# A change to a kernel

A Trainium2 kernel in raw Bass. Each change is traced through the code before it is run; then its result is given, and at the end why.

## The inputs

From the reference program:

~~~python
D_MODEL = 1024
BATCH = 1
SEQ = 2048
DEPTH = 1
HEAD_DIM = 64
FOX_HEADS = 8
FOX_WIDTH = FOX_HEADS * HEAD_DIM
DIFF_HEADS = 4
DIFF_V_DIM = 2 * HEAD_DIM
DIFF_WIDTH = DIFF_HEADS * DIFF_V_DIM
DIFF_QK_WIDTH = DIFF_HEADS * 2 * HEAD_DIM
MIX_WIDTH = FOX_WIDTH + DIFF_WIDTH
D_FF = 4 * D_MODEL
Q_BLOCK = 128
RMS_EPS = 1e-6
FORGET_BIAS_INIT = 3.0
LAMBDA_INIT_STD = 0.1
IN_SPLITS = (FOX_WIDTH, FOX_WIDTH, FOX_WIDTH, FOX_HEADS, DIFF_QK_WIDTH, DIFF_QK_WIDTH, DIFF_WIDTH)
IN_COLS = sum(IN_SPLITS)
kernel_name = "hybrid_fox_diffattn_block"
_drawn_inputs = setup_inputs
def setup_inputs(seed: int = 0) -> dict:
    key = jax.random.key(seed)
    ks = jax.random.split(key, 16)
    f32 = jnp.float32
    def gain(k, n):
        return 1.0 + 0.02 * jax.random.normal(k, (DEPTH, n), f32)
    return {
        "x": jax.random.normal(ks[0], (BATCH, SEQ, D_MODEL), f32),
        "g_pre_mix": gain(ks[1], D_MODEL),
        "w_in": jax.random.normal(ks[2], (DEPTH, D_MODEL, IN_COLS), f32) * D_MODEL ** -0.5,
        "b_forget": FORGET_BIAS_INIT + 0.1 * jax.random.normal(ks[3], (DEPTH, FOX_HEADS), f32),
        "lambda_q1": LAMBDA_INIT_STD * jax.random.normal(ks[4], (DEPTH, HEAD_DIM), f32),
        "lambda_k1": LAMBDA_INIT_STD * jax.random.normal(ks[5], (DEPTH, HEAD_DIM), f32),
        "lambda_q2": LAMBDA_INIT_STD * jax.random.normal(ks[6], (DEPTH, HEAD_DIM), f32),
        "lambda_k2": LAMBDA_INIT_STD * jax.random.normal(ks[7], (DEPTH, HEAD_DIM), f32),
        "g_subln": gain(ks[8], DIFF_V_DIM),
        "w_out": jax.random.normal(ks[9], (DEPTH, MIX_WIDTH, D_MODEL), f32) * MIX_WIDTH ** -0.5,
        "g_post_mix": gain(ks[10], D_MODEL),
        "g_pre_mlp": gain(ks[11], D_MODEL),
        "w_up": jax.random.normal(ks[12], (DEPTH, D_MODEL, D_FF), f32) * D_MODEL ** -0.5,
        "w_down": jax.random.normal(ks[13], (DEPTH, D_FF, D_MODEL), f32) * D_FF ** -0.5,
        "g_post_mlp": gain(ks[14], D_MODEL),
    }
def setup_inputs(seed=0):
    import zlib
    import numpy as np
    out = dict(_drawn_inputs(seed))
    spreads = {}
    factors = {'b_forget': 23.312,
     'g_subln': 3.849,
     'g_post_mix': 10.567,
     'g_pre_mlp': 37.481,
     'g_post_mlp': 60.904}
    for name, (base, spread) in spreads.items():
        noise = np.random.default_rng([zlib.crc32(name.encode()), seed]).standard_normal(out[name].shape)
        drawn = base * np.exp(spread * noise) if base else spread * noise
        out[name] = __import__('jax').numpy.asarray(drawn.astype(out[name].dtype))
    for name, factor in factors.items():
        out[name] = (out[name] * factor).astype(out[name].dtype)
    return out
~~~

## The kernel

This version passes the check below. Parts that the changes do not touch are left out, as marked.

~~~python
from collections import defaultdict, namedtuple
from contextlib import ExitStack
import concourse.bass as bass
from concourse import mybir
F32 = mybir.dt.float32
F32R = mybir.dt.float32r
ALU = mybir.AluOpType
ACT = mybir.ActivationFunctionType
AX = mybir.AxisListType
P = 128
D = 1024
S = 2048
KT = D // P
RT = S // P
HD = 64
DFF = 4 * D
EPS = 1e-6
FOX_HEADS = 8
DIFF_HEADS = 4
LAM_INIT = 0.2
LOGIT_COL = 3 * FOX_HEADS * HD
FOX, DIFF = 0, 1
ROOT = D ** -0.5
MASKED = -float(2 ** 100)
def f32(ap):
    return ap.bitcast(F32)
class Room:
    def __init__(self, nc, ctx, stage):
        self.nc, self.ctx, self.stage = nc, ctx, stage
    def sb(self, name, shape, dt=F32):
        return self.ctx.enter_context(self.nc.sbuf_tensor(f"{self.stage}_{name}", shape, dt))
    def ps(self, name, shape):
        return self.ctx.enter_context(self.nc.psum_tensor(f"{self.stage}_{name}", shape, F32))
    def sem(self, name):
        return self.ctx.enter_context(self.nc.semaphore(f"{self.stage}_{name}"))
Job = namedtuple("Job", "what n rb bank out")
def projection_jobs():
    names = []
    for g in range(4):
        names += [("logit", 0, g), ("qk", 0, g), ("qk", 1, g)]
    for c in range(2, 16):
        for rb in range(4):
            names.append(("qk", c, rb))
            if (c, rb) == (4, 0):
                names.append(("carry", 0, 0))
        if c % 8 == 7:
            names += [("val", c // 8, t) for t in range(RT)]
    jobs, outs = [], 0
    for m, (what, n, rb) in enumerate(names):
        bank = m % 4 if m < 12 else m % 8
        jobs.append(Job(what, n, rb, bank, outs if what != "carry" else None))
        outs += what != "carry"
    return jobs
def weight_pieces():
    jobs = projection_jobs()
    last = {}
    for m, job in enumerate(jobs):
        last[job.what, job.n] = m
    pieces = [("qk", 0, -1), ("qk", 1, -1)]
    for half in range(2):
# ... lines 61 to 72 left out
def column_of(what, n):
    if what == "qk":
        return n * P if n < 8 else LOGIT_COL + FOX_HEADS + (n - 8) * P
# ... lines 76 to 82 stand in the diff
    XR = 3
    OR = 4
    logits = nc.dram_tensor("logits", [2, H, S], F32).ap()
    jobs = projection_jobs()
# ... lines 87 to 89 left out
    for m, job in enumerate(jobs):
        last_job[job.what, job.n] = m
    before = {}
    on_bank = {}
    for m, job in enumerate(jobs):
        before[m] = on_bank.get(job.bank)
        on_bank[job.bank] = m
    splits_after = defaultdict(list)
    for z, (_, _, m) in enumerate(pieces):
# ... lines 99 to 104 stand in the diff
        for n, part in enumerate(parts):
            sequence.append(part)
# ... lines 107 to 109 left out
    with ExitStack() as ctx:
        r = Room(nc, ctx, "pj")
        ident = r.sb("ident", [P, P])
        ss = r.sb("ss", [P, RT])
        ms = r.sb("ms", [P, RT])
# ... lines 115 to 126 stand in the diff
            xin = e_room.sb("xin", [P, XR, D])
            xn = e_room.sb("xn", [P, 2, D])
# ... lines 129 to 131 left out
            wl = e_room.sb("wl", [P, KT, 2 * H], F32R)
# ... lines 133 to 140 left out
        v_hi = r.sb("v_hi", [P, KT, 512], F32R)
        v_lo = r.sb("v_lo", [P, KT, 512], F32R)
# ... lines 143 to 151 left out
        h_hi_ready = r.sem("h_hi_ready")
        h_ready = r.sem("h_ready")
        wl_ready = r.sem("wl_ready")
        w_hi_ready = r.sem("w_hi_ready")
        w_ready = r.sem("w_ready")
# ... lines 157 to 165 stand in the diff
        gate_act = r.sem("gate_act")
        block = ctx.enter_context(nc.Block())
# ... lines 168 to 173 stand in the diff
            slot = out_sb[:, job.out % OR, :]
            if job.what == "qk":
                return slot[:, z * 512:(z + 1) * 512]
            width = 64 if job.n == FOX else P
            return slot.rearrange("p (g z c) -> p g z c", z=2, c=width)[:, :, z, :]
        def acc_view(job):
            bank = acc[:, job.bank, :]
# ... lines 181 to 185 left out
        def split_to(z):
# ... lines 187 to 189 left out
            cols = slice(n * P, (n + 1) * P)
            return v_hi[:, :, cols], v_lo[:, :, cols]
        @block.sync
        def _(sp):
# ... lines 194 to 216 left out
            for job in jobs:
                if job.what == "logit":
# ... lines 219 to 229 stand in the diff
                pool.wait_ge(ss_ready, t + 1)
                pool.tensor_tensor(ms[:, t:t + 1], ss[:, t:t + 1], eps[:, :], ALU.add).then_inc(rstd_step, 1)
                pool.wait_ge(rstd_step, 2 * t + 1)
                pool.tensor_tensor(rstd[:, t:t + 1], ms[:, t:t + 1], power[:, :], ALU.pow).then_inc(rstd_step, 1)
            def split_lo(z):
                hi, lo = split_to(z)
                pool.wait_ge(w_hi_ready, z + 1)
                pool.tensor_tensor(lo, raw[:, z % 2], f32(hi), ALU.subtract).then_inc(w_ready, 1)
# ... lines 238 to 243 left out
            pool.affine_select(out=ident[:, :], in_=ident[:, :], compare_op=ALU.not_equal, fill=1.0,
                               base=0, pattern=[[-1, P]], channel_multiplier=1).then_inc(const_ready, 1)
# ... lines 246 to 254 left out
            split_lo(0)
            scale_row(4)
# ... lines 257 to 262 stand in the diff
            pool.memset(negs[:, :], -1.0).then_inc(rows_ready, 1)
            pool.memset(zeros[:, :], 0.0).then_inc(rows_ready, 1)
# ... lines 265 to 268 left out
            pool.affine_select(out=tri[:, :], in_=ones[:, :], compare_op=ALU.is_gt, fill=0.0,
                               base=0, pattern=[[1, P]], channel_multiplier=-1).then_inc(rows_ready, 1)
            pool.wait_ge(rows_ready, 5 + D4)
            pool.affine_select(out=tri[:, :].rearrange("p (h s) -> p h s", s=SEGS),
                               in_=tri[:, :].rearrange("p (h s) -> p h s", s=SEGS), compare_op=ALU.is_ge,
                               fill=0.0, base=0, pattern=[[-SEGS, H], [0, SEGS]], channel_multiplier=1)\
# ... lines 275 to 278 left out
            for rows, k, src in ((q_rows, 1, zeros), (q_rows, 2, ones), (q_rows, 3, zeros),
                                 (k_rows, 0, negs), (k_rows, 1, zeros), (k_rows, 3, zeros)):
                pool.dma_start(segments(rows, H, H + D4, k), src[0:D4 * SEGS, :]).then_inc(rows_stored, 16)
            for rows, k, src in ((q_rows, 2, negs), (q_rows, 3, negs), (k_rows, 0, ones), (k_rows, 1, ones)):
                pool.dma_start(segments(rows, 0, H, k), src[:, :]).then_inc(rows_stored, 16)
            for piece in range(2, len(pieces)):
                if pieces[piece][0] == "val0" and pieces[piece][1] == 0:
                    for k, src, step in ((0, c_hi, GATES - 1), (1, c_lo, GATES)):
                        pool.wait_ge(gate_step, step)
# ... lines 288 to 293 stand in the diff
            def square(t):
                act.wait_ge(x_loaded[t % XR], 16 * (t // XR + 1))
# ... lines 296 to 310 left out
            def store(job):
                act.wait_ge(evacuated, jobs.index(job) + 1)
                src = f32(out_sb[:, job.out % OR, :])
# ... lines 314 to 316 left out
                elif job.what == "qk":
                    act.dma_start(qk[job.n, :, :, job.rb * 512:(job.rb + 1) * 512].rearrange("z p n -> p z n"),
                                  src.rearrange("p (z n) -> p z n", z=2)).then_inc(stored[job.out % OR], 16)
                else:
                    act.dma_start(vals[job.n, :, job.rb * P:(job.rb + 1) * P, :].rearrange("i p c -> p i c"),
                                  src.rearrange("p (i c) -> p i c", c=256)).then_inc(stored[job.out % OR], 16)
# ... lines 323 to 325 left out
            act.activation(wl[:, :, 0:H], wl_raw[:, :, :], ACT.Copy).then_inc(wl_ready, 1)
            waiting = None
# ... lines 328 to 334 stand in the diff
                        split_hi(m - 2)
                    continue
# ... lines 337 to 339 left out
                if job.out is not None:
                    if job.what != "logit":
                        act.wait_ge(multiplied, m + 1)
                        if job.out >= OR:
                            act.wait_ge(stored[job.out % OR], 16 * (job.out // OR))
                        act.activation(out_view(job, 0), acc_view(job), ACT.Copy, scale=scale_of(job))\
                            .then_inc(out_hi, 1)
                    if waiting is not None:
                        store(waiting)
                    waiting = job
# ... lines 350 to 355 stand in the diff
                for z in splits_after[m]:
                    split_hi(z)
            store(waiting)
        @block.vector
        def _(dve):
            def normalise(t):
# ... lines 362 to 364 left out
                dve.scalar_tensor_tensor(out=xn[:, t % 2, :], in0=xin[:, t % XR, :], scalar=rstd[:, t:t + 1],
                                         in1=gain[:, :], op0=ALU.mult, op1=ALU.mult).then_inc(xn_ready, 1)
# ... lines 367 to 372 left out
            for t in range(2):
                normalise(t)
# ... lines 375 to 382 stand in the diff
                if hi < KT:
                    continue
                job = jobs[m]
                if job.what == "logit":
                    dve.wait_ge(multiplied, m + 1)
                    if job.out >= OR:
                        dve.wait_ge(stored[job.out % OR], 16 * (job.out // OR))
# ... lines 390 to 419 left out
                if m == carry_job - 4:
                    dve.wait_ge(gate_act, 2)
                    link(dve.tensor_tensor(t1[:, :], t1[:, :], lw[:, :], ALU.subtract))
                    link(dve.scalar_tensor_tensor(out=t1[:, :], in0=z[:, :], scalar=0.0, in1=t1[:, :],
# ... lines 424 to 429 stand in the diff
            for what, m, lo, hi in sequence:
                if what == "flip":
                    pe.wait_ge(xn_ready, m + 1)
                    if m > 1:
                        pe.wait_ge(h_ready, m - 1)
# ... lines 435 to 439 left out
                if lo == 0:
                    if before[m] is not None:
                        pe.wait_ge(evacuated, before[m] + 1)
# ... lines 443 to 475 stand in the diff
PROB_COLUMNS = 141 * 128
PRING = 4
TRING = 3
# ... lines 479 to 485 left out
def attention_blocks():
    blocks, qb = [], 0
    for u in range(8):
        kind, i = u % 2, u // 2
        order = (0, 1, 2, 3) if kind == FOX else (1, 3, 2, 0)
        for J in order:
            for s in range(2 if kind == FOX else 1):
                blocks.append(Block(len(blocks), kind, i, J, s, u, qb))
            qb += 1
    return blocks
def attention_scores(blocks):
    scores = []
# ... lines 498 to 515 left out
    places, former, owner, at = {}, {}, [None] * (PROB_COLUMNS // P), 0
# ... lines 517 to 527 left out
    def __init__(self):
        self.steps, self.number, self.lines = [], {}, {}
    def step(self, what, arg, engine, holds, urgency, after=(), result=None, line=None):
# ... lines 531 to 533 left out
        after = [self.number[a] for a in after if a is not None]
# ... lines 535 to 540 left out
        for n, (_, _, _, _, _, _, after, ahead) in enumerate(self.steps):
# ... lines 542 to 580 left out
def attention_steps(blocks, scores, turns):
# ... lines 582 to 586 left out
    for sc in scores:
# ... lines 588 to 599 left out
    def load(what, arg, urgency, after=()):
        holds = 0.6 if what == "load_v" else 2.6
        if (what, arg) not in loaded:
# ... lines 603 to 605 left out
        held = u - (2 if p < 2 else 1)
        user, last = ("score", last_score) if what == "load_k" else ("pv", last_pv)
        load(what, (u, p), urgency, [(user, last[held, p])] if held >= 0 else ())
    def variance(b, urgency):
        before = diffs.index(b) - 1
# ... lines 611 to 617 left out
        pair = pairs[q]
# ... lines 619 to 635 left out
    for b in blocks:
        ahead, mine, fox = by_block[b.n], turns_of[b.n], b.kind == FOX
        load("load_q", q_blocks[b.qb], b.n - 2, [("score", last_q[b.qb - 2])] if b.qb >= 2 else ())
        for k, sc in enumerate(ahead):
# ... lines 640 to 704 left out
        elif b.s == 1:
            due.append(["spread", b.qb, SPREAD_LAG])
        if b is blocks[-1]:
# ... lines 708 to 714 stand in the diff
    steps = attention_steps(blocks, scores, turns)
    places, former = probability_columns(blocks)
    pairs = [[b for b in blocks if b.qb == q] for q in range(blocks[-1].qb + 1)]
# ... lines 718 to 721 left out
    for what, arg in steps:
        if what in ("turn", "var", "spread"):
# ... lines 724 to 732 left out
    for sc in scores:
# ... lines 734 to 741 left out
    def k_slot(u, p):
        return 2 * (u % 2) + p if p < 2 else 2 + p
    def k_value(u, p, fox, diff):
        return sum(fox if w % 2 == FOX else diff for w in range(u + 1) if k_slot(w, p) == k_slot(u, p))
    def q_value(b):
        return sum(64 if w.kind == FOX else 80 for w in {v.qb: v for v in blocks}.values()
# ... lines 748 to 771 stand in the diff
        corr = r.sb("corr", [P, SETS, 4, 2])
        total = r.sb("total", [P, SETS, 4, 2])
        factor = r.sb("factor", [P, SETS, 4, 2])
        row = r.sb("row", [P, 2, 4])
# ... lines 776 to 796 stand in the diff
        corrected = r.sem("corrected")
# ... lines 798 to 812 left out
        o_pow = r.sem("o_pow")
# ... lines 814 to 818 left out
        def tile1(sc):
            return probs1[:, tile_no[sc.b, sc.a] % 2, sc.lo:sc.lo + sc.width]
        def wait_mixed(eng, b, a):
# ... lines 822 to 868 stand in the diff
                    if held >= 0:
                        sp.wait_ge(p_used, max(t.n for t in turns if blocks[t.b].u == held and t.j // 4 == p) + 1)
                    sp.dma_start(f32(v_sb[:, k_slot(u, p)]),
                                 vals[u % 2, u // 2, 512 * p:512 * p + 512, :].rearrange("(t k) c -> k t c", k=P))\
                      .then_inc(v_loaded[k_slot(u, p)], 16)
                elif what == "store":
                    q, first = arg, pairs[arg][0]
                    sp.wait_ge(x_free, ring_at["spread", q] + 1)
                    sp.dma_start(mixT[first.i + (0 if first.kind == FOX else 4), :, 512 * first.J:512 * first.J + 512],
                                 o_sb[:, q % ORING, :]).then_inc(o_stored[q % ORING], 16)
            for s in range(ORING):
# ... lines 880 to 896 stand in the diff
                ins.then_inc(row_step, 1)
                pool.wait_ge(row_step, steps_done[0])
            for what, arg in steps:
                if what == "fix":
                    n, a = arg
                    low = probs[:, places[n, a]:places[n, a] + 1024]
                    first, second = (sc for sc in scores if (sc.b, sc.a) == arg and side(sc) == 0)
# ... lines 904 to 907 left out
                elif what == "mix" and arg[1] not in DVE_TILES:
# ... lines 909 to 911 left out
                    base = mix_done[arg]
# ... lines 913 to 932 left out
                elif what == "rows":
                    b, par = arg, arg.n % SETS
                    if b.kind == FOX:
# ... lines 936 to 938 left out
                        if b.qb >= 2:
                            pool.wait_ge(x_ready, ring_at["spread", b.qb - 2] + 1)
                        if last_score[b.n].parts == 2:
                            pool.wait_ge(corrected, top_no[last_score[b.n].g] + 1)
                            row_link(pool.tensor_tensor(total[:, par, :, 0], rsum[:, par, :, 0, 0],
                                                        corr[:, par, :, 0], ALU.mult))
                            row_link(pool.tensor_tensor(total[:, par, :, 0], total[:, par, :, 0],
                                                        rsum[:, par, :, 0, 1], ALU.add))
# ... lines 947 to 953 stand in the diff
                        d = diff_no[b.n]
                        sums = total[:, par, :, 0] if last_score[b.n].parts == 2 else rsum[:, par, :, 0, 0]
                        pool.wait_ge(chained, chain_done[b.n, 0])
                        if d >= 4:
                            pool.wait_ge(x_free, ring_at["var", diffs[d - 4]] + 1)
                        pool.tensor_tensor(squares[:, d % 4, :], sums, sums, ALU.mult).then_inc(squared, 1)
                elif what == "o_pow":
                    q = arg.qb
# ... lines 962 to 977 stand in the diff
                    act.wait_ge(topped, top_no[sc.g] + 1)
                    act.activation(corr[:, par, sc.a, s:s + 1], nmax[:, par, sc.a, s, 0:1], ACT.Exp, scale=-1.0,
# ... lines 980 to 1007 left out
                elif what == "o_half":
# ... lines 1009 to 1012 left out
                    act.activation(o_half[:, :], ps_o[64:P, :], ACT.Copy).then_inc(o_half_ready, 1)
                elif what == "o_sq":
                    d = diff_no[arg.n]
                    act.wait_ge(p_used, last_turn[arg.n].n + 1)
                    if d:
                        act.wait_ge(x_ready, ring_at["var", diffs[d - 1]] + 1)
# ... lines 1019 to 1039 stand in the diff
                ins.then_inc(chained, 1)
                if needed:
                    dve.wait_ge(chained, links[0])
            for what, arg in steps:
                if what == "max":
                    sc, par, s = arg, arg.b % SETS, side(arg)
                    dve.wait_ge(scored, sc.g + 1)
# ... lines 1047 to 1109 left out
                elif what == "o_var":
# ... lines 1111 to 1113 left out
                    if d:
                        dve.wait_ge(o_pow, d)
                    dve.scalar_tensor_tensor(out=var[:, :], in0=squares[:, d % 4, :], scalar=EPS,
# ... lines 1117 to 1123 stand in the diff
                seen.add(key)
                return new
            for what, arg in steps:
                if what == "score":
# ... lines 1128 to 1135 left out
                    for lo in range(sc.lo, sc.lo + sc.width, 512):
                        p = lo // 512
                        if first_use(("k", b.u, p)):
                            pe.wait_ge(k_loaded[k_slot(b.u, p)], k_value(b.u, p, 64, 80))
                        width = min(512, sc.lo + sc.width - lo)
                        chunks.append((k_slot(b.u, p), width, lo - sc.lo))
                    for slot, width, at in chunks:
# ... lines 1143 to 1149 stand in the diff
                                         k1[:, slot, sc.s, 0:width], start=False, stop=True)
                    last.then_inc(scored, 1)
# ... lines 1152 to 1188 left out
                elif what == "var":
                    at = ring_at["var", arg]
# ... lines 1191 to 1197 stand in the diff
                    q, at, first = arg, ring_at["spread", arg], pairs[arg][0]
                    if first.kind == FOX:
                        pe.wait_ge(summed, fox_no[pairs[q][1].n] + 1)
                    else:
                        pe.wait_ge(o_pow, diff_no[first.n] + 1)
                    pe.wait_ge(x_free, at - TRING + 1)
# ... lines 1204 to 1210 left out
def mix_out(nc, mixT, w_out, x, g_post_mix, g_pre_mlp, x2, h2T, rows_hi, rows_lo):
    with ExitStack() as ctx:
        r = Room(nc, ctx, "mo")
        w_hi = r.sb("w_hi", [P, KT, D], F32R)
        w_lo = r.sb("w_lo", [P, KT, D], F32R)
# ... lines 1216 to 1221 left out
        h_hi = r.sb("h_hi", [P, 2, KT, P], F32R)
        h_lo = r.sb("h_lo", [P, 2, KT, P], F32R)
        g_post = r.sb("g_post", [P, D])
        g_pre = r.sb("g_pre", [P, D])
        ident = r.sb("ident", [P, P])
# ... lines 1227 to 1230 left out
        acc = r.ps("acc", [P, 2, D])
# ... lines 1232 to 1241 left out
        multiplied = r.sem("multiplied")
# ... lines 1243 to 1247 left out
        h_hi_ready = r.sem("h_hi_ready")
        h_ready = r.sem("h_ready")
# ... lines 1250 to 1428 left out
def mlp(nc, h_hi, h_lo, h2T, w_up, w_down, x2, g_post_mlp, out):
# ... lines 1430 to 1434 left out
    RB = SW // 512
    UB = FT * RB
    YB = ST * D // 512
    XS = 4
# ... lines 1439 to 1479 left out
        stored = [r.sem(f"stored{s}") for s in range(XS)]
# ... lines 1481 to 1758 left out
def hybrid_block(nc, x, g_pre_mix, w_in, b_forget, lambda_q1, lambda_k1, lambda_q2, lambda_k2,
                 g_subln, w_out, g_post_mix, g_pre_mlp, w_up, w_down, g_post_mlp, out):
    qk = nc.dram_tensor("qk", [16, 2, P, S], F32).ap()
    vals = nc.dram_tensor("vals", [2, 4, S, 256], F32).ap()
    q_rows = nc.dram_tensor("q_rows", [4, FOX_HEADS + DIFF_HEADS, S], F32).ap()
    k_rows = nc.dram_tensor("k_rows", [4, FOX_HEADS + DIFF_HEADS, S], F32).ap()
# ... lines 1765 to 1772 stand in the diff
        rows_lo = r.sb("rows_lo", [P, KT, S // 2], F32R)
        mix_out(nc, mixT, w_out, x, g_post_mix, g_pre_mlp, x2, h2T, rows_hi, rows_lo)
# ... lines 1775 to 1792 left out
~~~

## The check

Each version is built for the chip and then run in the instruction-level simulator with its race detector on. The run must end, and the outputs must be finite and agree with the reference within bounds. A version can fail by a data race, a semaphore race, a deadlock, NaN or inf, wrong values, a read of memory that it has not written, or a refusal by the build. The simulator fills memory that was never written with NaN and refuses most reads of bytes that still belong to an earlier tile. The race detector takes semaphore waits and drains, with what follows from them, as order. Queue order serves between TensorE's matmuls and transposes, except in the row-tile case below; on another engine it does not order a compute instruction's write after an earlier compute instruction's read, whatever the distance. It also counts as data races, when nothing orders them, two engines on one PSUM bank and 32-partition quadrant, reads included; two matmuls from different row tiles of one tiling mode into one bank and quadrant; and two Pool instructions in which different Q7 cores both read or both write the same 16 partitions, the cores being counted from each operand's start partition. A wait on an engine's compute instruction covers its earlier compute instructions. Most reads of SBUF or PSUM bytes last written under another tensor's name are refused, padding included.

## Change 1, to the kernel above

~~~diff
--- before.py
+++ after.py
@@ -76,7 +76,54 @@
     if what == "val0":
         return 1024 + n * P
     return LOGIT_COL + FOX_HEADS + 1024 + n * P
-def project(nc, x, g_pre_mix, w_in, b_forget, qk, vals, q_rows, k_rows):
+class Lasting:
+    def __init__(self, nc, ctx):
+        with ExitStack() as first:
+            r = Room(nc, first, "pj")
+            self.out_sb = r.sb("out_sb", [P, 4, 1024], F32R)
+            self.h_early = r.sb("h_early", [P, 2, KT, S // 2], F32R)
+        r = Room(nc, ctx, "at")
+        self.p_hi = r.sb("p_hi", [P, 4, 512], F32R)
+        self.p_lo = r.sb("p_lo", [P, 4, 512], F32R)
+        self.q1 = r.sb("q1", [P, 2, 2, 512], F32R)
+        self.q2 = r.sb("q2", [P, 2, 2, 512], F32R)
+        self.k1 = r.sb("k1", [P, 6, 2, 512], F32R)
+        self.k2 = r.sb("k2", [P, 6, 2, 512], F32R)
+        self.ident_r = r.sb("ident_r", [P, P], F32R)
+        self.mask_q = r.sb("mask_q", [P, P], F32R)
+        self.mean = r.sb("mean", [P, 1])
+        self.half_power = r.sb("half_power", [P, 4])
+        self.inverse = r.sb("inverse", [P, 4])
+        self.lam_s = r.sb("lam_s", [P, 4])
+        self.nlam = r.sb("nlam", [P, 1])
+        self.gsub = r.sb("gsub", [P, 1])
+        self.stored = [r.sem(f"stored{s}") for s in range(4)]
+        self.rows_stored = r.sem("rows_stored")
+        self.q_loaded = [r.sem(f"q_loaded{n}") for n in range(2)]
+        self.k_loaded = [r.sem(f"k_loaded{n}") for n in range(6)]
+def load_query(sp, b, keep, qk, q_rows):
+    n, cols = b.qb % 2, slice(512 * b.J, 512 * b.J + 512)
+    src = qk[(0 if b.kind == FOX else 8) + b.i, :, :, cols].rearrange("z (s r) n -> z r s n", s=2)
+    sp.dma_start(f32(keep.q1[0:64, n]), src[0]).then_inc(keep.q_loaded[n], 16)
+    sp.dma_start(f32(keep.q1[64:P, n]), src[1]).then_inc(keep.q_loaded[n], 16)
+    sp.dma_start(f32(keep.q2[64:P, n]), src[0]).then_inc(keep.q_loaded[n], 16)
+    if b.kind == FOX:
+        sp.dma_start(f32(keep.q2[0:4, n]), q_rows[:, 2 * b.i:2 * b.i + 2, cols]).then_inc(keep.q_loaded[n], 16)
+    else:
+        for s in range(2):
+            sp.dma_start(f32(keep.q2[0:4, n, s]), q_rows[:, FOX_HEADS + b.i, cols]).then_inc(keep.q_loaded[n], 16)
+def load_keys(sp, u, p, n, keep, qk, k_rows):
+    kind, i, cols = u % 2, u // 2, slice(512 * p, 512 * p + 512)
+    src = qk[(4 if kind == FOX else 12) + i, :, :, cols].rearrange("z (s r) n -> z r s n", s=2)
+    sp.dma_start(f32(keep.k1[0:64, n]), src[0]).then_inc(keep.k_loaded[n], 16)
+    sp.dma_start(f32(keep.k1[64:P, n]), src[0]).then_inc(keep.k_loaded[n], 16)
+    sp.dma_start(f32(keep.k2[64:P, n]), src[1]).then_inc(keep.k_loaded[n], 16)
+    if kind == FOX:
+        sp.dma_start(f32(keep.k2[0:4, n]), k_rows[:, 2 * i:2 * i + 2, cols]).then_inc(keep.k_loaded[n], 16)
+    else:
+        for s in range(2):
+            sp.dma_start(f32(keep.k2[0:4, n, s]), k_rows[:, FOX_HEADS + i, cols]).then_inc(keep.k_loaded[n], 16)
+def project(nc, keep, x, g_pre_mix, w_in, b_forget, lams, g_subln, qk, vals, q_rows, k_rows):
     H, D4 = FOX_HEADS, DIFF_HEADS
     SEGS = P // H
     SEG = S // SEGS
@@ -99,6 +146,10 @@
         splits_after[m].append(z)
     hi_no = {m: sum(1 for job in jobs[:m + 1] if job.what in ("qk", "val")) for m in range(len(jobs))}
     carry_job = next(m for m, job in enumerate(jobs) if job.what == "carry")
+    early_done = next(m for m, job in enumerate(jobs) if job.what == "val" and job.n == DIFF and job.rb == RT // 2 - 1)
+    blocks = attention_blocks()
+    early_queries = [next(b for b in blocks if b.qb == q) for q in range(2)]
+    out_sb, stored, rows_stored = keep.out_sb, keep.stored, keep.rows_stored
     sequence = [("flip", t, 0, 0) for t in range(4)]
     for g in range(4):
         parts = [("job", 3 * g, 0, KT)] + [("job", 3 * g + n, lo, lo + 4) for n in (1, 2) for lo in (0, 4)]
@@ -115,12 +166,11 @@
         rstd = r.sb("rstd", [P, RT])
         power = r.sb("power", [P, 1])
         eps = r.sb("eps", [P, 1])
-        h_hi = r.sb("h_hi", [P, KT, S], F32R)
-        h_lo = r.sb("h_lo", [P, KT, S], F32R)
+        h_late = r.sb("h_late", [P, 2, KT, S // 2], F32R)
         raw = r.sb("raw", [P, 2, KT, P])
         w_hi = r.sb("w_hi", [P, 2, KT, P], F32R)
         w_lo = r.sb("w_lo", [P, 2, KT, P], F32R)
-        out_sb = r.sb("out_sb", [P, OR, 1024], F32R)
+        lam_in = r.sb("lam_in", [P, 4, HD])
         acc = r.ps("acc", [P, 8, 512])
         with ExitStack() as early:
             e_room = Room(nc, early, "pje")
@@ -157,9 +207,12 @@
         multiplied = r.sem("multiplied")
         out_hi = r.sem("out_hi")
         evacuated = r.sem("evacuated")
-        stored = [r.sem(f"stored{s}") for s in range(OR)]
         rows_ready = r.sem("rows_ready")
-        rows_stored = r.sem("rows_stored")
+        const_loaded = r.sem("const_loaded")
+        const_pool = r.sem("const_pool")
+        const_dve = r.sem("const_dve")
+        const_act = r.sem("const_act")
+        cleared = r.sem("cleared")
         b_loaded = r.sem("b_loaded")
         z_loaded = r.sem("z_loaded")
         gate_step = r.sem("gate_step")
@@ -168,6 +221,10 @@
         w_v = w_in.rearrange("o (t p) c -> p (o t) c", p=P)
         ROWS = 16 * 16
         GATES = 13
+        def held(z, row, rows):
+            half = keep.h_early if row < S // 2 else h_late
+            at = row % (S // 2)
+            return half[:, z, :, at:at + rows]
         def pair(t):
             return acc[:, 4 + 2 * (t % 2):6 + 2 * (t % 2), :].rearrange("p b (k r) -> p (b k) r", r=P)
         def out_view(job, z):
@@ -219,11 +276,22 @@
                     sp.wait_ge(stored[job.out % OR], 16 * (job.out // OR + 1))
             for n, dst in enumerate((z, z2)):
                 sp.dma_start(dst[:, :], logits[n].rearrange("h (s j) -> (h s) j", j=SEG)).then_inc(z_loaded, 16)
+            for n, v in enumerate(lams):
+                sp.dma_start(lam_in[:, n, :], v[0:1, :].to_broadcast([P, HD])).then_inc(const_loaded, 16)
+            sp.dma_start(keep.gsub[:, :], g_subln.rearrange("o d -> d o")).then_inc(const_loaded, 16)
             for piece in range(4, len(pieces)):
                 load_piece(piece)
-            for s in range(OR):
-                sp.wait_ge(stored[s], 16 * sum(1 for job in jobs if job.out is not None and job.out % OR == s))
+            for job in jobs:
+                if job.what == "qk" and job.n in (0, 4):
+                    sp.wait_ge(stored[job.out % OR], 16 * (job.out // OR + 1))
             sp.wait_ge(rows_stored, ROWS)
+            sp.wait_ge(multiplied, early_done + 1)
+            sp.wait_ge(cleared, 1)
+            load_query(sp, early_queries[0], keep, qk, q_rows)
+            sp.wait_ge(cleared, 2)
+            load_keys(sp, 0, 0, 0, keep, qk, k_rows)
+            load_query(sp, early_queries[1], keep, qk, q_rows)
+            load_keys(sp, 0, 1, 1, keep, qk, k_rows)
         @block.gpsimd
         def _(pool):
             def scale_row(t):
@@ -257,6 +325,15 @@
             split_lo(1)
             for t in range(5, RT):
                 scale_row(t)
+            for t in (keep.ident_r, keep.mask_q):
+                pool.memset(f32(t[:, :]), 0.0).then_inc(const_pool, 1)
+            pool.memset(keep.mean[:, :], 1.0 / P).then_inc(const_pool, 1)
+            pool.memset(keep.half_power[:, :], -0.5).then_inc(const_pool, 1)
+            pool.memset(keep.inverse[:, :], -1.0).then_inc(const_pool, 1)
+            pool.wait_ge(const_pool, 2)
+            for t, op, fill in ((keep.ident_r, ALU.not_equal, 1.0), (keep.mask_q, ALU.is_ge, MASKED)):
+                pool.affine_select(out=t[:, :], in_=f32(t[:, :]), compare_op=op, fill=fill,
+                                   base=0, pattern=[[-1, P]], channel_multiplier=1).then_inc(const_pool, 1)
             pool.iota(pos[:, :], pattern=[[1, SEG]], base=0, channel_multiplier=SEG,
                       allow_small_or_imprecise_dtypes=True).then_inc(rows_ready, 1)
             pool.memset(ones[:, :], 1.0).then_inc(rows_ready, 1)
@@ -288,6 +365,9 @@
                         pool.dma_start(segments(q_rows, 0, H, k), f32(src[:, :])).then_inc(rows_stored, 16)
                         pool.dma_start(segments(k_rows, 0, H, k + 2), f32(src[:, :])).then_inc(rows_stored, 16)
                 split_lo(piece)
+            pool.wait_ge(multiplied, early_done + 1)
+            pool.memset(f32(keep.q2[0:64, :, :, :]), 0.0).then_inc(cleared, 1)
+            pool.memset(f32(keep.k2[0:64, :, :, :]), 0.0).then_inc(cleared, 1)
         @block.scalar
         def _(act):
             act.preload_act_table_set("natural_log_exp_and_others")
@@ -328,7 +408,7 @@
             for what, m, lo, hi in sequence:
                 if what == "flip":
                     act.wait_ge(flipped, m + 1)
-                    act.activation(h_hi[:, :, bass.ts(m, P)], pair(m), ACT.Copy).then_inc(h_hi_ready, 1)
+                    act.activation(held(0, m * P, P), pair(m), ACT.Copy).then_inc(h_hi_ready, 1)
                     if m + 3 < RT:
                         square(m + 3)
                     if m in (2, 3):
@@ -350,6 +430,9 @@
                 if m == carry_job - 7:
                     act.wait_ge(gate_step, 3)
                     act.activation(e[:, :], az[:, :], ACT.Exp, scale=-1.0).then_inc(gate_act, 1)
+                if m == carry_job + 4:
+                    act.wait_ge(const_dve, 2)
+                    act.activation(keep.lam_s[:, 2:4], keep.lam_s[:, 0:2], ACT.Exp).then_inc(const_act, 1)
                 if m == carry_job - 5:
                     act.wait_ge(gate_step, 4)
                     act.activation(lw[:, :], w[:, :], ACT.Ln).then_inc(gate_act, 1)
@@ -375,8 +458,8 @@
             for what, m, lo, hi in sequence:
                 if what == "flip":
                     dve.wait_ge(h_hi_ready, m + 1)
-                    dve.tensor_tensor(h_lo[:, :, bass.ts(m, P)], pair(m), f32(h_hi[:, :, bass.ts(m, P)]),
-                                      ALU.subtract).then_inc(h_ready, 1)
+                    dve.tensor_tensor(held(1, m * P, P), pair(m), f32(held(0, m * P, P)), ALU.subtract)\
+                       .then_inc(h_ready, 1)
                     if m + 2 < RT:
                         normalise(m + 2)
                     continue
@@ -424,6 +507,23 @@
                                                   op0=ALU.min, op1=ALU.add))
                     dve.wait_ge(rows_ready, 6 + D4)
                     link(dve.tensor_tensor_scan(c[:, :], t1[:, :], zeros[:, :], 0.0, ALU.add, ALU.add))
+                if m == carry_job + 2:
+                    dve.wait_ge(const_pool, 7)
+                    dve.wait_ge(const_loaded, 80)
+                    lam_v = lam_in[:, :, :].rearrange("p (a b) d -> p a b d", b=2)
+                    dve.tensor_tensor(lam_v[:, :, 0, :], lam_v[:, :, 0, :], lam_v[:, :, 1, :], ALU.mult)\
+                       .then_inc(const_dve, 1)
+                    dve.wait_ge(const_dve, 1)
+                    dve.tensor_reduce(keep.lam_s[:, 0:2], lam_v[:, :, 0, :], AX.X, ALU.add).then_inc(const_dve, 1)
+                if m == carry_job + 6:
+                    dve.wait_ge(const_act, 1)
+                    dve.tensor_tensor(keep.nlam[:, :], keep.lam_s[:, 3:4], keep.lam_s[:, 2:3], ALU.subtract)\
+                       .then_inc(const_dve, 1)
+                    dve.wait_ge(const_dve, 3)
+                    dve.tensor_scalar(keep.nlam[:, :], keep.nlam[:, :], LAM_INIT, None, ALU.subtract)\
+                       .then_inc(const_dve, 1)
+                    dve.tensor_scalar(keep.gsub[:, :], keep.gsub[:, :], 1.0 - LAM_INIT, None, ALU.mult)\
+                       .then_inc(const_dve, 1)
         @block.tensor
         def _(pe):
             pe.wait_ge(const_ready, 4)
@@ -443,33 +543,32 @@
                     elif m >= 12:
                         pe.wait_ge(h_ready, RT)
                 if job.what == "logit":
-                    rows = slice(job.rb * 512, (job.rb + 1) * 512)
+                    h_hi, h_lo = (held(z, job.rb * 512, 512) for z in range(2))
                     pe.wait_ge(wl_ready, 2)
                     pe.wait_ge(h_ready, 4 * job.rb + 4)
                     for k in range(KT):
-                        pe.matmul(acc[0:2 * H, job.bank, :], wl[:, k, :], h_hi[:, k, rows], start=(k == 0),
-                                  stop=False)
-                        last = pe.matmul(acc[0:2 * H, job.bank, :], wl[:, k, :], h_lo[:, k, rows],
+                        pe.matmul(acc[0:2 * H, job.bank, :], wl[:, k, :], h_hi[:, k], start=(k == 0), stop=False)
+                        last = pe.matmul(acc[0:2 * H, job.bank, :], wl[:, k, :], h_lo[:, k],
                                          start=False, stop=(k == KT - 1))
                 elif job.what == "carry":
                     pe.wait_ge(gate_step, GATES - 3)
                     last = pe.matmul(acc[:, job.bank, 0:1], tri[:, :], c[:, SEG - 1:SEG], start=True, stop=True)
                 elif job.what == "qk":
-                    rows = slice(job.rb * 512, (job.rb + 1) * 512)
+                    h_hi, h_lo = (held(z, job.rb * 512, 512) for z in range(2))
                     s = job.n % 2
                     pe.wait_ge(w_ready, piece_at["qk", job.n] + 1)
                     for k in range(lo, hi):
-                        pe.matmul(acc[:, job.bank, :], w_hi[:, s, k], h_hi[:, k, rows], start=(k == 0), stop=False)
-                        pe.matmul(acc[:, job.bank, :], w_hi[:, s, k], h_lo[:, k, rows], start=False, stop=False)
-                        last = pe.matmul(acc[:, job.bank, :], w_lo[:, s, k], h_hi[:, k, rows],
+                        pe.matmul(acc[:, job.bank, :], w_hi[:, s, k], h_hi[:, k], start=(k == 0), stop=False)
+                        pe.matmul(acc[:, job.bank, :], w_hi[:, s, k], h_lo[:, k], start=False, stop=False)
+                        last = pe.matmul(acc[:, job.bank, :], w_lo[:, s, k], h_hi[:, k],
                                          start=False, stop=(k == KT - 1))
                 else:
-                    rows = bass.ts(job.rb, P)
+                    h_hi, h_lo = (held(z, job.rb * P, P) for z in range(2))
                     pe.wait_ge(w_ready, piece_at[f"val{job.n}", 3] + 1)
                     for k in range(KT):
-                        pe.matmul(acc[:, job.bank, :], h_hi[:, k, rows], v_hi[:, k, :], start=(k == 0), stop=False)
-                        pe.matmul(acc[:, job.bank, :], h_lo[:, k, rows], v_hi[:, k, :], start=False, stop=False)
-                        last = pe.matmul(acc[:, job.bank, :], h_hi[:, k, rows], v_lo[:, k, :],
+                        pe.matmul(acc[:, job.bank, :], h_hi[:, k], v_hi[:, k, :], start=(k == 0), stop=False)
+                        pe.matmul(acc[:, job.bank, :], h_lo[:, k], v_hi[:, k, :], start=False, stop=False)
+                        last = pe.matmul(acc[:, job.bank, :], h_hi[:, k], v_lo[:, k, :],
                                          start=False, stop=(k == KT - 1))
                 if hi == KT:
                     last.then_inc(multiplied, 1)
@@ -708,7 +807,7 @@
             while due:
                 advance(end, True)
     return walk.order()
-def attend(nc, qk, vals, q_rows, k_rows, lams, g_subln, mixT):
+def attend(nc, keep, qk, vals, q_rows, k_rows, mixT):
     blocks = attention_blocks()
     scores = attention_scores(blocks)
     turns = attention_turns(blocks)
@@ -748,24 +847,16 @@
                    if w.qb <= b.qb and w.qb % 2 == b.qb % 2)
     with ExitStack() as ctx:
         r = Room(nc, ctx, "at")
-        k1 = r.sb("k1", [P, 6, 2, 512], F32R)
-        k2 = r.sb("k2", [P, 6, 2, 512], F32R)
-        q1 = r.sb("q1", [P, 2, 2, 512], F32R)
-        q2 = r.sb("q2", [P, 2, 2, 512], F32R)
+        k1, k2, q1, q2, p_hi, p_lo = keep.k1, keep.k2, keep.q1, keep.q2, keep.p_hi, keep.p_lo
+        k_loaded, q_loaded = keep.k_loaded, keep.q_loaded
+        ident_r, nlam, gsub = keep.ident_r, keep.nlam, keep.gsub
+        ident = f32(ident_r[:, :])
         v_sb = r.sb("v_sb", [P, 6, 4, 256], F32R)
         probs = r.sb("probs", [P, PROB_COLUMNS])
         probs1 = r.sb("probs1", [P, 2, S])
-        p_hi = r.sb("p_hi", [P, PRING, 512], F32R)
-        p_lo = r.sb("p_lo", [P, PRING, 512], F32R)
         o_sb = r.sb("o_sb", [P, ORING, 512])
         o_half = r.sb("o_half", [64, 512])
         o_sq = r.sb("o_sq", [P, 512])
-        ident_r = r.sb("ident_r", [P, P], F32R)
-        ident = f32(ident_r[:, :])
-        mask_q = r.sb("mask_q", [P, P], F32R)
-        mean = r.sb("mean", [P, 1])
-        half_power = r.sb("half_power", [P, 4])
-        inverse = r.sb("inverse", [P, 4])
         nmax = r.sb("nmax", [P, SETS, 4, 2, 2])
         rsum = r.sb("rsum", [P, SETS, 4, 2, 2])
         top = r.sb("top", [P, SETS, 4, 2])
@@ -776,21 +867,10 @@
         wide = r.sb("wide", [P, 2, 4, 2, 64])
         squares = r.sb("squares", [P, 4, 4])
         var = r.sb("var", [P, 4])
-        lam_s = r.sb("lam_s", [P, 4])
-        nlam = r.sb("nlam", [P, 1])
-        gsub = r.sb("gsub", [P, 1])
-        made = o_sq[:, 0:2 * P].rearrange("p (a n) -> p a n", n=P)
-        lam_in = o_sq[:, 2 * P:4 * P].rearrange("p (a d) -> p a d", d=HD)
         ps_s = r.ps("ps_s", [P, 2, 1024])
         ps_t = r.ps("ps_t", [P, TRING, 512])
         ps_o = r.ps("ps_o", [P, 512])
-        const_loaded = r.sem("const_loaded")
-        const_pool = r.sem("const_pool")
-        const_dve = r.sem("const_dve")
-        const_act = r.sem("const_act")
-        k_loaded = [r.sem(f"k_loaded{n}") for n in range(6)]
         v_loaded = [r.sem(f"v_loaded{n}") for n in range(6)]
-        q_loaded = [r.sem(f"q_loaded{n}") for n in range(2)]
         scored = r.sem("scored")
         maxed = r.sem("maxed")
         topped = r.sem("topped")
@@ -822,47 +902,26 @@
             eng.wait_ge(mixed_dve if a in DVE_TILES else mixed, mix_done[b, a])
         def side(sc):
             return 0 if blocks[sc.b].kind == FOX else sc.s
+        outs = sum(1 for job in projection_jobs() if job.out is not None)
+        def wait_projected(eng):
+            for s in range(4):
+                eng.wait_ge(keep.stored[s], 16 * ((outs + 3 - s) // 4))
         @block.sync
         def _(sp):
+            wait_projected(sp)
             for what, arg in steps:
                 if what == "load_k":
                     u, p = arg
-                    kind, i, n = u % 2, u // 2, k_slot(u, p)
                     held = u - (2 if p < 2 else 1)
                     if held >= 0:
                         sp.wait_ge(scored, max(sc.g for sc in scores if blocks[sc.b].u == held
                                                and sc.lo < 512 * (p + 1) and sc.lo + sc.width > 512 * p) + 1)
-                    else:
-                        sp.wait_ge(const_pool, 2)
-                    cols = slice(512 * p, 512 * p + 512)
-                    src = qk[(4 if kind == FOX else 12) + i, :, :, cols].rearrange("z (s r) n -> z r s n", s=2)
-                    sp.dma_start(f32(k1[0:64, n]), src[0]).then_inc(k_loaded[n], 16)
-                    sp.dma_start(f32(k1[64:P, n]), src[0]).then_inc(k_loaded[n], 16)
-                    sp.dma_start(f32(k2[64:P, n]), src[1]).then_inc(k_loaded[n], 16)
-                    if kind == FOX:
-                        sp.dma_start(f32(k2[0:4, n]), k_rows[:, 2 * i:2 * i + 2, cols]).then_inc(k_loaded[n], 16)
-                    else:
-                        for s in range(2):
-                            sp.dma_start(f32(k2[0:4, n, s]), k_rows[:, FOX_HEADS + i, cols])\
-                              .then_inc(k_loaded[n], 16)
+                    if u or p >= 2:
+                        load_keys(sp, u, p, k_slot(u, p), keep, qk, k_rows)
                 elif what == "load_q":
-                    b, n = arg, arg.qb % 2
-                    if b.qb >= 2:
-                        sp.wait_ge(scored, max(sc.g for sc in scores if blocks[sc.b].qb == b.qb - 2) + 1)
-                    else:
-                        sp.wait_ge(const_pool, 1)
-                    cols = slice(512 * b.J, 512 * b.J + 512)
-                    src = qk[(0 if b.kind == FOX else 8) + b.i, :, :, cols].rearrange("z (s r) n -> z r s n", s=2)
-                    sp.dma_start(f32(q1[0:64, n]), src[0]).then_inc(q_loaded[n], 16)
-                    sp.dma_start(f32(q1[64:P, n]), src[1]).then_inc(q_loaded[n], 16)
-                    sp.dma_start(f32(q2[64:P, n]), src[0]).then_inc(q_loaded[n], 16)
-                    if b.kind == FOX:
-                        sp.dma_start(f32(q2[0:4, n]), q_rows[:, 2 * b.i:2 * b.i + 2, cols])\
-                          .then_inc(q_loaded[n], 16)
-                    else:
-                        for s in range(2):
-                            sp.dma_start(f32(q2[0:4, n, s]), q_rows[:, FOX_HEADS + b.i, cols])\
-                              .then_inc(q_loaded[n], 16)
+                    if arg.qb >= 2:
+                        sp.wait_ge(scored, max(sc.g for sc in scores if blocks[sc.b].qb == arg.qb - 2) + 1)
+                        load_query(sp, arg, keep, qk, q_rows)
                 elif what == "load_v":
                     u, p = arg
                     held = u - (2 if p < 2 else 1)
@@ -880,17 +939,6 @@
                 sp.wait_ge(o_stored[s], 16 * ((len(pairs) + ORING - 1 - s) // ORING))
         @block.gpsimd
         def _(pool):
-            pool.memset(f32(q2[0:64, :, :, :]), 0.0).then_inc(const_pool, 1)
-            pool.memset(f32(k2[0:64, :, :, :]), 0.0).then_inc(const_pool, 1)
-            pool.memset(made[:, :, :], 0.0).then_inc(const_pool, 1)
-            pool.memset(mean[:, :], 1.0 / P).then_inc(const_pool, 1)
-            pool.memset(half_power[:, :], -0.5).then_inc(const_pool, 1)
-            pool.memset(inverse[:, :], -1.0).then_inc(const_pool, 1)
-            pool.wait_ge(const_pool, 6)
-            pool.affine_select(out=made[:, 0, :], in_=made[:, 0, :], compare_op=ALU.not_equal, fill=1.0,
-                               base=0, pattern=[[-1, P]], channel_multiplier=1).then_inc(const_pool, 1)
-            pool.affine_select(out=made[:, 1, :], in_=made[:, 1, :], compare_op=ALU.is_ge, fill=MASKED,
-                               base=0, pattern=[[-1, P]], channel_multiplier=1).then_inc(const_pool, 1)
             steps_done = [0]
             def row_link(ins):
                 steps_done[0] += 1
@@ -947,7 +995,7 @@
                             sums = total[:, par, :, 0]
                         else:
                             sums = rsum[:, par, :, 0, 0]
-                        row_link(pool.tensor_tensor(row[:, b.qb % 2, :], sums, inverse[:, :], ALU.pow))
+                        row_link(pool.tensor_tensor(row[:, b.qb % 2, :], sums, keep.inverse[:, :], ALU.pow))
                         pool.tensor_copy(wide[:, b.qb % 2, :, b.s, :],
                                          row[:, b.qb % 2, :].unsqueeze(2).to_broadcast([P, 4, 64])).then_inc(summed, 1)
                     else:
@@ -962,16 +1010,10 @@
                     pool.wait_ge(x_free, ring_at["var", arg] + 1)
                     if q >= 2:
                         pool.wait_ge(x_ready, ring_at["spread", q - 2] + 1)
-                    pool.tensor_tensor(row[:, q % 2, :], var[:, :], half_power[:, :], ALU.pow).then_inc(o_pow, 1)
+                    pool.tensor_tensor(row[:, q % 2, :], var[:, :], keep.half_power[:, :], ALU.pow).then_inc(o_pow, 1)
         @block.scalar
         def _(act):
-            for n, v in enumerate(lams):
-                act.wait_ge(const_pool, 3)
-                act.dma_start(lam_in[:, n, :], v[0:1, :].to_broadcast([P, HD])).then_inc(const_loaded, 16)
-            act.dma_start(gsub[:, :], g_subln.rearrange("o d -> d o")).then_inc(const_loaded, 16)
-            act.preload_act_table_set("natural_log_exp_and_others")
-            act.wait_ge(const_dve, 4)
-            act.activation(lam_s[:, 2:4], lam_s[:, 0:2], ACT.Exp).then_inc(const_act, 1)
+            wait_projected(act)
             for what, arg in steps:
                 if what == "corr":
                     sc, par, s = arg, arg.b % SETS, side(arg)
@@ -1019,21 +1061,6 @@
                     act.activation(o_sq[:, :], ps_o[:, :], ACT.Square).then_inc(o_squared, 1)
         @block.vector
         def _(dve):
-            dve.wait_ge(const_pool, 8)
-            for n, t in enumerate((ident_r, mask_q)):
-                dve.tensor_copy(t[:, :], made[:, n, :]).then_inc(const_dve, 1)
-            dve.wait_ge(const_loaded, 80)
-            lam_v = lam_in[:, :, :].rearrange("p (a b) d -> p a b d", b=2)
-            dve.tensor_tensor(lam_v[:, :, 0, :], lam_v[:, :, 0, :], lam_v[:, :, 1, :], ALU.mult)\
-               .then_inc(const_dve, 1)
-            dve.wait_ge(const_dve, 3)
-            dve.tensor_reduce(lam_s[:, 0:2], lam_v[:, :, 0, :], AX.X, ALU.add).then_inc(const_dve, 1)
-            dve.wait_ge(const_act, 1)
-            dve.tensor_tensor(nlam[:, :], lam_s[:, 3:4], lam_s[:, 2:3], ALU.subtract).then_inc(const_dve, 1)
-            dve.wait_ge(const_dve, 5)
-            dve.tensor_scalar(nlam[:, :], nlam[:, :], LAM_INIT, None, ALU.subtract).then_inc(const_dve, 1)
-            dve.tensor_scalar(gsub[:, :], gsub[:, :], 1.0 - LAM_INIT, None, ALU.mult).then_inc(const_dve, 1)
-            dve.wait_ge(const_dve, 7)
             links = [0]
             def link(ins, needed=True):
                 links[0] += 1
@@ -1117,7 +1144,6 @@
                                              in1=ps_t[:, at % TRING, 0:4], op0=ALU.mult, op1=ALU.add).then_inc(x_free, 1)
         @block.tensor
         def _(pe):
-            pe.wait_ge(const_dve, 2)
             seen = set()
             def first_use(key):
                 new = key not in seen
@@ -1143,7 +1169,7 @@
                         pe.matmul(ps_s[:, sc.g % 2, at:at + width], q2[:, n, sc.s, q], k2[:, slot, sc.s, 0:width],
                                   start=True, stop=False)
                     if sc.part == sc.parts - 1:
-                        pe.matmul(ps_s[:, sc.g % 2, sc.width - P:sc.width], ident_r[:, :], mask_q[:, :],
+                        pe.matmul(ps_s[:, sc.g % 2, sc.width - P:sc.width], ident_r[:, :], keep.mask_q[:, :],
                                   start=False, stop=False)
                     for slot, width, at in chunks:
                         last = pe.matmul(ps_s[:, sc.g % 2, at:at + width], q1[:, n, sc.s, q],
@@ -1191,7 +1217,7 @@
                     pe.wait_ge(o_squared, diff_no[arg.n] + 1)
                     pe.wait_ge(x_free, at - TRING + 1)
                     for a in range(4):
-                        last = pe.matmul(ps_t[:, at % TRING, a:a + 1], o_sq[:, a * P:(a + 1) * P], mean[:, :],
+                        last = pe.matmul(ps_t[:, at % TRING, a:a + 1], o_sq[:, a * P:(a + 1) * P], keep.mean[:, :],
                                          start=True, stop=True)
                     last.then_inc(x_ready, 1)
                 elif what == "spread":
@@ -1765,8 +1791,11 @@
     mixT = nc.dram_tensor("mixT", [KT, P, S], F32).ap()
     x2 = nc.dram_tensor("x2", [S, D], F32).ap()
     h2T = nc.dram_tensor("h2T", [2, KT, P, S // 2], F32).ap()
-    project(nc, x, g_pre_mix, w_in, b_forget, qk, vals, q_rows, k_rows)
-    attend(nc, qk, vals, q_rows, k_rows, (lambda_q1, lambda_k1, lambda_q2, lambda_k2), g_subln, mixT)
+    with ExitStack() as ctx:
+        keep = Lasting(nc, ctx)
+        project(nc, keep, x, g_pre_mix, w_in, b_forget, (lambda_q1, lambda_k1, lambda_q2, lambda_k2), g_subln,
+                qk, vals, q_rows, k_rows)
+        attend(nc, keep, qk, vals, q_rows, k_rows, mixT)
     with ExitStack() as ctx:
         r = Room(nc, ctx, "h2")
         rows_hi = r.sb("rows_hi", [P, KT, S // 2], F32R)
~~~

### Trace

1. Hunks in order.
 - `Lasting`: opens `out_sb` (16 KiB) and `h_early` (64 KiB), releases them, then opens `p_hi`, `p_lo`, `q1`, `q2`, `k1`, `k2`, small constants, and semaphores `stored`, `rows_stored`, `q_loaded`, `k_loaded`. `load_query` and `load_keys` become functions.
 - `project` setup: `early_done`, `early_queries`; `h_late` and `lam_in`; five new semaphores; `held`.
 - SP: loads constants, then waits and prefetches two queries and two key pieces.
 - Pool: builds constants early, clears `q2`, `k2` at the end.
 - ACT and DVE: `held` views; the lambda chain at `carry_job + 2`, `+4`, `+6`.
 - PE: operands through `held`.
 - `attend`: uses `keep`, drops local constants and their waits, adds `wait_projected` on SP and ACT, and skips the prefetched loads.
 - Caller: one `ExitStack` around both stages.

2. Overlay bytes per partition. `p_hi` and `p_lo` are 4*512*4 = 8192 each, 16384 together, which is `out_sb` (4*1024*4). `q1`, `q2` are 8192 each, `k1`, `k2` 24576 each, 65536 together, which is `h_early` (2*8*1024*4). So with allocation as a stack `ident_r` starts at 81920, past both old tensors. Constants written in mid projection do not touch live `h_early`.

3. Is there space? In `attend` the same tensors exist as before, only the order differs, so its total does not move. In `project` 128 KiB of h plus 16 KiB of `out_sb` becomes 80 + 64 KiB, plus roughly 2 KiB of constants and `lam_in`. Some allocations are left out, so the total cannot be formed; the growth is small.

4. `held` by hand. Logit rb=0: row 0, `h_early`, columns 0:512. rb=1: row 512, columns 512:1024. rb=2: row 1024, `h_late`, at 0. Flip m=7: row 896, columns 896:1024; m=15: `h_late` 896:1024. No view crosses the halves. `h_hi[:, k]` is [P, 512] or [P, 128], the former operand shape.

5. When is `h_early` dead? Its readers are qk jobs with rb 0 and 1, and value jobs with rb 0..7. The last chunk c=15 precedes the DIFF values, whose rb=7 job is `early_done`; later jobs, rb 8..15, read `h_late`. Each job gives one increment at `hi == KT`, so `multiplied >= early_done + 1` covers the job. PE matmuls complete in order. The ACT writes and DVE reads of this half sit before `h_ready`, for which PE waited. Both Pool, before its memsets, and SP, before its DMAs, take the wait.

6. Could a row DMA into `q2[0:4]` race the memset of `q2[0:64]`? SP has `sp.wait_ge(cleared, 1)` before the query and `cleared, 2` before keys. Pool instructions complete in turn on `cleared`, both memsets start at partition 0. Later loads of slots 2..5 are issued by SP after those waits as well. Partitions 4..63 hold zeros written under `q2`/`k2`, 64..127 and 0..3 come by DMA, so the whole stationary read is written under the right name.

7. Prefetch sources. `blocks` for u=0 are FOX, i=0, J=0,1,2,3, so qb 0 and 1 are J=0 and 1 and read `qk[0]`; keys read `qk[4]`. SP waits on all qk jobs with n in (0, 4), each at `16 * (job.out // OR + 1)`. Within a slot the next store cannot start before the former ended, because the writer of `out_sb` waits `stored` first; hence no mixed increments. The row tensors need `rows_stored` 256, waited. Slots: `k_slot(0,0)=0`, `k_slot(0,1)=1`, matching the arguments. Four DMAs give 64, which is what `k_value` and `q_value` expect. `if u or p >= 2` skips exactly (0,0) and (0,1); queries below 2 are skipped.

8. Deadlock at SP's new waits? All pieces are loaded before them, and nothing printed in the projection waits for SP afterwards. Pool's `multiplied` wait follows its last `split_lo`. It closes.

9. Constants. Pool gives 2+3 = 5 memset increments, waits 2, which are the two matrices it reads back in place, then two selects make 7. DVE waits 7 and 80 = 5*16. Pool reaches them after `scale_row(15)`, before the iota chain that DVE already needs at `carry_job - 4`. Values: identity by `not_equal` fill 1.0, mask by `is_ge` fill -2^100, same pattern as the removed code. The output is now F32R directly from Pool; Pool already writes F32R in `split_lo`, and 0, 1 and a power of two need no rounding. The Trainium skill does not speak of this select with such an output, which leaves some build risk.

10. Lambda chain. carry is job 21 (12 + 4 + 4 jobs, then (4,0)). DVE at 23: product, `const_dve` 1, waited, reduction 2. ACT at 25 waits 2, Exp, `const_act` 1. DVE at 27 waits it, subtract gives 3, waited, then 4 and 5. The `const_dve` wait of ACT at 25 needs only DVE through 23, which needs ACT's earlier evacuation of 23, so no cycle. `gsub` is loaded under the 80.

11. What replaces the removed waits in `attend`? PE lost `const_dve, 2`, DVE `const_dve, 7`. The writes now lie in the previous `Block`. The old code let Pool memset `q2` and `k2` at once over projection memory, which needs the block boundary to order engines. The boundary's code is not printed.

12. DMAs in flight across the boundary are another matter: stores from `out_sb` may still read bytes that become `p_hi`, `p_lo`. With `outs` stores, slot s receives (outs+3-s)//4 of them, the number in `wait_projected`. SP waits before reading `qk` and `vals`, ACT before anything. Could DVE write `p_lo` or `p_hi` first? The turn code is left out, but a turn transposes probabilities, which come from Exp on ACT, after its wait. DVE's score maxima touch other memory. The prefetches still in flight are met by `k_loaded` and `q_loaded` before PE reads. The table preload removed from `attend` was the same set as the projection's, so Exp and Square keep their set.

13. Handles used after release, `out_sb` and `h_early`: `xin`, `xn` and `wl` in `e_room` appear to follow the same pattern, with the closing lines left out. The names `pj_` and `at_` do not repeat among the printed lines.

14. Weighing: no fault was found. The riskiest new access is the prefetch with memset over `h_early` while value jobs still run, closed by `sp.wait_ge(multiplied, early_done + 1)` and `cleared`. Next is `p_hi` over `out_sb`, closed by `wait_projected(act)`. Remaining doubt lies in hidden allocation lines and the Pool select into F32R. The forecast is a pass.

Verdict before the run: it passes the check (chance of passing: 86 in 100).

### Result

The version passed the check.

## Why change 1 passed

A near version deadlocked:

~~~text
DeadlockException: Deadlock detected!
simulate(): machine quiescent with 54 timeline(s) still parked — deadlock:
  core 0 I-11127: parked on SemWait { wait: SyncWait { sync_type: semaphore, id: 153, ant_name: Some("at_exped"), wait_mode: sem_ge_imm, wait_value: Some(1), wait_reg: None }, receive_overhead_ns: 29 }
  core 0 I-11148
~~~

From that version to this one:

~~~diff
--- before.py
+++ after.py
@@ -903,5 +903,5 @@
         def side(sc):
             return 0 if blocks[sc.b].kind == FOX else sc.s
-        outs = 96 + 32 + 4
+        outs = sum(1 for job in projection_jobs() if job.out is not None)
         def wait_projected(eng):
             for s in range(4):
~~~

The new boundary is most fragile in `wait_projected`, which SP and ACT run before their first step. The last stores of `project` may still be reading `out_sb`, whose bytes become `p_hi` and `p_lo`, and filling `vals`. The wait must be large enough to cover every store and no larger than what arrives. `outs = sum(1 for job in projection_jobs() if job.out is not None)` gives 4 logit, 64 qk and 32 val jobs, 100 in all; carry has no `out`. Each `stored[s]` therefore receives 25 stores, and `16 * ((outs + 3 - s) // 4)` is 400 for all four slots.

The near version had `outs = 96 + 32 + 4`, that is 132, so each slot waited for 528. No further increment of `stored` is printed in `attend`, so SP and ACT could never pass. The message shows a wait on `at_exped` for 1. That is likely a consumer of the first Exp on ACT, which stood behind the impossible wait. The printed excerpt does not name the `stored` wait itself. The rule comes from the code: a `wait_ge` above the sum of all increments never ends.

The early clearing of `q2` and `k2` over `h_early` is kept right by `pool.wait_ge(multiplied, early_done + 1)`, and the prefetch by the same wait on SP and by `cleared`.

On a chip. No chip run of this version is shown, and a pass in the simulator leaves that open.

The trace in hindsight. The forecast was right. Steps 5 and 12 decided it. Step 12 checked the division per slot, "(outs+3-s)//4", but never evaluated `outs`; recounted, it is 100, or 25 per slot and 400 per semaphore. Step 5's list of the readers of `h_early` is incomplete: the logit jobs with rb 0 and 1 read it too, as step 4 shows, but they come before `early_done`, so the conclusion stands. Step 6 speaks only of the stationary read, which is `q2`; `k2` is the moving operand, and it is fully written as well. The run settles step 9's doubt about Pool's select into F32R as far as build and simulator go, and step 3's about space. Step 11 rested on the unprinted boundary code, step 12 on the left-out turn code, and step 13 on left-out lines.

To carry over. When a later stage takes over a semaphore from an earlier one and waits for its final value, enumerate the job list to count the increments per slot, and compare that sum with the waited value: too high hangs, too low leaves stores in flight.
